# A change to a kernel

A Trainium2 kernel in Tile for eight cores. Each change is traced through the code before it is run; then its result is given, and at the end why.

## The inputs

From the reference program:

~~~python
D_MODEL = 1024
BATCH = 1
SEQ = 2048
DEPTH = 1
DEC_BATCH = 1
DEC_SEQ = 2048
PAST_LEN = 128
HEAD_DIM = 64
N_HEADS = 8
N_KV_HEADS = 2
Q_PER_KV = N_HEADS // N_KV_HEADS
ATTN_WIDTH = N_HEADS * HEAD_DIM
KV_WIDTH = N_KV_HEADS * HEAD_DIM
N_FGROUPS = 8
FGROUP_DIM = 64
F_WIDTH = N_FGROUPS * FGROUP_DIM
MIX_WIDTH = ATTN_WIDTH + F_WIDTH
IN_WIDTH = ATTN_WIDTH + 2 * KV_WIDTH + ATTN_WIDTH + F_WIDTH + F_WIDTH
PLE_DIM = 256
GRID_W = 64
Q_BLOCK = 128
ROPE_THETA = 10000.0
EPS = 1e-6
kernel_name = "hybrid_gqa_fnet_encoder"
_drawn_inputs = setup_float32
def setup_float32(seed: int = 0) -> dict:
    key = jax.random.key(0)
    ks = jax.random.split(key, 16)
    f32 = jnp.float32
    nrm = lambda k, shape, s: jax.random.normal(k, shape, f32) * s
    return {
        "x_prompt": nrm(ks[0], (BATCH, SEQ, D_MODEL), 1.0),
        "x_sample": nrm(ks[1], (DEC_BATCH, DEC_SEQ, D_MODEL), 1.0),
        "p_prompt": nrm(ks[2], (DEPTH, BATCH, SEQ, PLE_DIM), 1.0),
        "p_sample": nrm(ks[3], (DEPTH, DEC_BATCH, DEC_SEQ, PLE_DIM), 1.0),
        "g_norm": 1.0 + nrm(ks[4], (DEPTH, D_MODEL), 0.02),
        "w_in": nrm(ks[5], (DEPTH, D_MODEL, IN_WIDTH), D_MODEL ** -0.5),
        "g_q": 1.0 + nrm(ks[6], (DEPTH, HEAD_DIM), 0.02),
        "g_k": 1.0 + nrm(ks[7], (DEPTH, HEAD_DIM), 0.02),
        "w_fmix": nrm(ks[8], (DEPTH, N_FGROUPS, FGROUP_DIM, FGROUP_DIM), FGROUP_DIM ** -0.5),
        "w_out": nrm(ks[9], (DEPTH, MIX_WIDTH, D_MODEL), MIX_WIDTH ** -0.5),
        "g_ple": 1.0 + nrm(ks[10], (DEPTH, D_MODEL), 0.02),
        "w_ple_gate": nrm(ks[11], (DEPTH, D_MODEL, D_MODEL), D_MODEL ** -0.5),
        "w_ple": nrm(ks[12], (DEPTH, PLE_DIM, D_MODEL), PLE_DIM ** -0.5),
        "g_final": 1.0 + nrm(ks[13], (D_MODEL,), 0.02),
    }
def setup_float32(seed=0):
    import zlib
    import numpy as np
    out = dict(_drawn_inputs(seed))
    spreads = {}
    factors = {'g_norm': 7.738,
     'g_q': 8.0,
     'g_k': 8.0,
     'g_ple': 64.0,
     'g_final': 7.503,
     'p_prompt': 2.987,
     'p_sample': 2.979,
     'w_ple_gate': 4.461,
     'w_ple': 2.982}
    for name, (base, spread) in spreads.items():
        noise = np.random.default_rng([zlib.crc32(name.encode()), seed]).standard_normal(out[name].shape)
        drawn = base * np.exp(spread * noise) if base else spread * noise
        out[name] = __import__('jax').numpy.asarray(drawn.astype(out[name].dtype))
    for name, factor in factors.items():
        out[name] = (out[name] * factor).astype(out[name].dtype)
    return out
def setup_inputs():
    return {k: jnp.asarray(v).astype(jnp.bfloat16) for k, v in setup_float32(0).items()}
~~~

## The kernel

This version passes the check below.

~~~python
import numpy as np
import concourse.bass as bass
import concourse.tile as tile
from concourse import mybir
from concourse.libnrt import (
    TRN2_NUM_CORES_PER_NODE,
    PhysicalAddress,
    get_dma_mask_from_physical,
    logical_to_physical_core_id,
)
F16 = mybir.dt.float16
F32 = mybir.dt.float32
BF16 = mybir.dt.bfloat16
ALU = mybir.AluOpType
ACTF = mybir.ActivationFunctionType
AX = mybir.AxisListType
GROUP = [list(range(8))]
N, D, EPS = 2048, 1024, 1e-6
def input_shard_spec():
    return {}
def _tables():
    rows = N // 64
    inv = 10000.0 ** (-np.arange(16, dtype=np.float64) / 16)
    row = np.repeat(np.arange(rows), 64)[:, None] * inv[None]
    col = np.tile(np.arange(64), rows)[:, None] * inv[None]
    ang = np.concatenate([row, row, col, col], -1)
    cos, sin = np.cos(ang), np.sin(ang)
    sgn = np.where((np.arange(64) // 16) % 2 == 0, -1.0, 1.0)
    sin = sin * sgn
    rope = np.zeros((8, 128, 2, 2, 64), np.float16)
    i = np.arange(128)
    for j in range(8):
        for ab, tok in enumerate((128 * j + i, 1920 - 128 * j + i)):
            rope[j, :, ab, 0] = cos[tok]
            rope[j, :, ab, 1] = sin[tok]
    cs = np.zeros((8, 128, 8, 2, 129), np.float16)
    cx = np.zeros((8, 8, 2, 129), np.float16)
    sc = 1.0 / np.sqrt(N)
    for j in range(8):
        k = 128 * j + np.arange(129)
        for r in range(8):
            n = 128 * r + i
            th = 2 * np.pi * ((n[:, None] * k[None]) % N) / N
            cs[j, :, r, 0] = np.cos(th) * sc
            cs[j, :, r, 1] = np.sin(th) * sc
            th = 2 * np.pi * (((1920 - 128 * r) * k) % N) / N
            cx[j, r, 0] = np.cos(th) * sc
            cx[j, r, 1] = np.sin(th) * sc
    ch = np.zeros((64, 3, 4, 128), np.float16)
    nq = np.zeros((64, 8, 8), np.float16)
    cp = np.arange(64)
    for s in range(4):
        for c in range(32):
            a = 2 * np.pi * ((c * cp) % 64) / 64
            ch[:, 0, s, 32 * s + c] = np.cos(a) / 16
            ch[:, 1, s, 32 * s + c] = np.sin(a) / 16
            ch[:, 2, s, 32 * s + c] = -np.sin(a) / 16
    for g in range(8):
        nq[:, g, g] = np.where(cp % 2 == 0, 1.0, -1.0) / 16
    return rope, cs, cx, ch, nq, np.eye(128, dtype=np.float16)
def _senders():
    node = TRN2_NUM_CORES_PER_NODE
    plans = []
    for parity in (0, 1):
        phys = [logical_to_physical_core_id(lg, parity, trn_type="TRN2") for lg in range(node)]
        plans.append({ps: (lg % 8, phys[lg - lg % 8], get_dma_mask_from_physical(ps, phys[lg - lg % 8])) for lg, ps in enumerate(phys)})
    return plans
def kernel(tc, ins, outs):
    nc = tc.nc
    rope_d, cs_d, cx_d, ch_d, nq_d, id_d = [nc.inline_tensor(t, name=f"tbl{i}") for i, t in enumerate(_tables())]
    xs = [ins["x_prompt"], ins["x_sample"]]
    ps = [ins["p_prompt"], ins["p_sample"]]
    w_in = ins["w_in"][0].rearrange("(a p) c -> p a c", p=128)
    j = nc.sync.partition_id()
    offs = [j * 128, j * (-128) + 1920]
    from contextlib import ExitStack
    es = ExitStack()
    with es:
        P = es.enter_context(tc.tile_pool(name="persist", bufs=1))
        DR = es.enter_context(tc.tile_pool(name="dr", bufs=1, space=bass.MemoryType.DRAM))
        PS = es.enter_context(tc.tile_pool(name="ps", bufs=1, space=bass.MemoryType.PSUM))
        WK = es.enter_context(tc.tile_pool(name="wk", bufs=2))
        S1 = es.enter_context(tc.tile_pool(name="s1", bufs=1))
        W1 = es.enter_context(tc.tile_pool(name="w1", bufs=2))
        def misc(shape, dt=F32):
            return PS.tile(shape, dt, tag="m", bufs=1, name="m")
        def big(shape, dt=F32):
            return PS.tile(shape, dt, tag="S", bufs=3, name="S")
        us = S1.tile([128, 4, 1024], F16, tag="a1", name="us")
        ueo = S1.tile([128, 2, 8, 2, 128], F16, tag="a2", name="ueo")
        ue, uo = ueo[:, 0], ueo[:, 1]
        wf = S1.tile([128, 8, 512], BF16, tag="b1", name="wf")
        wfc = S1.tile([128, 8, 520], F16, tag="b2", name="wfc")
        wkv = S1.tile([128, 8, 256], BF16, tag="c", name="wkv")
        wq = S1.tile([128, 8, 512], BF16, tag="q", name="wq")
        uT = S1.tile([128, 8, 512], F16, tag="u", name="uT")
        wga = S1.tile([128, 8, 512], BF16, tag="ga", name="wga")
        wgf = S1.tile([128, 8, 512], BF16, tag="gf", name="wgf")
        ident = P.tile([128, 128], F16, name="ident")
        nc.scalar.dma_start(out=ident[:], in_=id_d[:, :])
        gn = P.tile([128, 8], BF16, name="gn")
        wfm = P.tile([64, 8, 64], BF16, name="wfm")
        cht = S1.tile([64, 3, 4, 128], F16, tag="d", name="cht")
        nqt = P.tile([64, 8, 8], F16, name="nqt")
        nc.scalar.dma_start(out=gn[:], in_=ins["g_norm"][0].rearrange("(a p) -> p a", p=128))
        xr = P.tile([128, 4, 1024], BF16, name="xr")
        for s in range(2):
            for ab in range(2):
                nc.sync.dma_start(out=xr[:, s * 2 + ab], in_=xs[s][0, bass.ds(offs[ab], 128), :])
        nc.sync.dma_start(out=wkv[:], in_=w_in[:, :, 512:768])
        rope = S1.tile([128, 2, 2, 64], F16, name="rope")
        nc.sync.dma_start(out=rope[:], in_=rope_d[bass.ds(j, 1)].rearrange("o p a b c -> (o p) a b c"))
        gqk = P.tile([128, 2, 64], BF16, name="gqk")
        nc.gpsimd.dma_start(out=gqk[:, 0], in_=ins["g_q"][0].partition_broadcast(128))
        nc.gpsimd.dma_start(out=gqk[:, 1], in_=ins["g_k"][0].partition_broadcast(128))
        nc.sync.dma_start(out=wf[:], in_=w_in[:, :, 1280:1792])
        nc.sync.dma_start(out=wq[:], in_=w_in[:, :, 0:512])
        pT = P.tile([128, 2, 512], BF16, name="pT")
        for s in range(2):
            for ab in range(2):
                b = s * 2 + ab
                nc.sync.dma_start_transpose(out=pT[:, :, b * 128:(b + 1) * 128], in_=ps[s][0, 0, bass.ds(offs[ab], 128), :])
        nc.sync.dma_start(out=wga[:], in_=w_in[:, :, 768:1280])
        gple = P.tile([128, 8], BF16, name="gple")
        cst = P.tile([128, 8, 2, 129], F16, name="cst")
        cxt = P.tile([8, 2, 129], F16, name="cxt")
        mhalf = P.tile([128, 16], F32, name="mhalf")
        nc.gpsimd.memset(mhalf[:], -0.5)
        mone = P.tile([128, 16], F32, name="mone")
        nc.gpsimd.memset(mone[:], -1.0)
        kvs = S1.tile([128, 2, 516], F16, name="kvs")
        kva = [P.tile([128, 8, 516], F16, tag=f"kva{s}", name=f"kva{s}") for s in range(2)]
        ksw = [P.tile([128, 8, 256], F16, tag=f"ksw{s}", name=f"ksw{s}") for s in range(2)]
        gs = S1.tile([128, 2, 520], F16, name="gs")
        gall = [P.tile([128, 8, 520], F16, tag=f"gall{s}", name=f"gall{s}") for s in range(2)]
        vview = kvs[:, :, 256:516].rearrange("p s (b k c) -> p s b k c", b=2, k=2)
        for s in range(2):
            nc.gpsimd.memset(vview[:, s, :, :, 64:65], 2.0)
        wv = wf[:].rearrange("p a (g c) -> p a g c", g=8)
        cosv = wfc[:, :, 0:256].rearrange("p a (g c) -> p a g c", g=8)
        sinv = wfc[:, :, 264:520].rearrange("p a (g c) -> p a g c", g=8)
        nc.gpsimd.memset(sinv[:, :, :, 0:1], 0.0)
        nc.gpsimd.dma_start(out=wfm[:], in_=ins["w_fmix"][0].rearrange("g c d -> c g d"))
        nc.gpsimd.dma_start(out=nqt[:], in_=nq_d[:, :, :])
        ones = S1.tile([128, 512], BF16, name="ones")
        nc.vector.memset(ones[:], 0.0)
        gn32 = P.tile([128, 8], F32, name="gn32")
        nc.vector.tensor_copy(out=gn32[:], in_=gn[:])
        warm = P.tile([128, 8], F32, name="warm")
        nc.scalar.activation(out=warm[:], in_=mhalf[:, 0:8], func=ACTF.Exp)
        qz = P.tile([128, 8, 512], F16, tag="qz", name="qz")
        region = tc.manual_schedule(engines={mybir.EngineType.PE, mybir.EngineType.DVE, mybir.EngineType.Activation, mybir.EngineType.Pool, mybir.EngineType.SP})
        region.__enter__()
        wup = misc([128, 512])
        for _ in range(24):
            nc.tensor.matmul(wup[:], lhsT=ones[:, 0:128], rhs=ones[:], start=True, stop=True)
        ssx = P.tile([128, 4], F32, name="ssx")
        m4 = P.tile([128, 4], F32, name="m4")
        r4 = P.tile([128, 4], F32, name="r4")
        jx = S1.tile([128, 1024], BF16, tag="d", name="jx")
        def square(b, eng):
            if eng is nc.scalar:
                nc.scalar.activation(out=jx[:], in_=xr[:, b], func=ACTF.Square, accum_out=ssx[:, b:b + 1])
            else:
                nc.vector.scalar_tensor_tensor(out=us[:, b], in0=xr[:, b], scalar=1.0, in1=xr[:, b], op0=ALU.mult, op1=ALU.mult, accum_out=ssx[:, b:b + 1])
        def rnorm(s):
            c = slice(2 * s, 2 * s + 2)
            nc.vector.tensor_scalar(out=m4[:, c], in0=ssx[:, c], scalar1=1.0 / D, scalar2=EPS, op0=ALU.mult, op1=ALU.add)
            nc.gpsimd.tensor_tensor(out=r4[:, c], in0=m4[:, c], in1=mhalf[:, 0:2], op=ALU.pow)
        def scale(s):
            for b in (2 * s, 2 * s + 1):
                nc.vector.tensor_scalar(out=us[:, b], in0=xr[:, b], scalar1=r4[:, b:b + 1], scalar2=None, op0=ALU.mult)
        pxs = {}
        def trans(s):
            px = big([128, 8, 2, 128], F16)
            for ab in range(2):
                for a in range(8):
                    nc.tensor.transpose(px[:, a, ab], us[:, 2 * s + ab, a * 128:(a + 1) * 128], ident[:])
            pxs[s] = px
        def evac(s):
            px = pxs[s]
            for a in range(8):
                o, i = uT[:, a, s * 256:(s + 1) * 256], px[:, a].rearrange("p b t -> p (b t)")
                if a >= 4:
                    nc.scalar.activation(out=o, in_=i, func=ACTF.Copy, scale=gn32[:, a:a + 1])
                else:
                    nc.vector.tensor_scalar(out=o, in0=i, scalar1=gn32[:, a:a + 1], scalar2=None, op0=ALU.mult)
        tab = S1.tile([128, 2, 2, 2, 64], F16, name="tab")
        v = lambda a: a.rearrange("p (k h c) -> p k h c", k=2, h=2)
        def tabs(t):
            for ab in range(2):
                nc.vector.tensor_tensor(out=tab[:, t, ab, 0], in0=rope[:, ab, 0], in1=gqk[:, t], op=ALU.mult)
                nc.vector.tensor_tensor(out=v(tab[:, t, ab, 1]), in0=v(rope[:, ab, 1]), in1=v(gqk[:, t])[:, :, ::-1], op=ALU.mult)
        pks = {}
        def kvmm(s):
            pk = big([128, 2, 256])
            for ab in range(2):
                for a in range(8):
                    nc.tensor.matmul(pk[:, ab], lhsT=uT[:, a, s * 256 + ab * 128:s * 256 + ab * 128 + 128], rhs=wkv[:, a], start=a == 0, stop=a == 7)
            pks[s] = pk
        rot = lambda a: a.rearrange("p n (k h c) -> p n k h c", k=2, h=2)[:, :, :, ::-1]
        kst = {}
        def kcopy(s):
            kr = W1.tile([128, 4, 64], F16, tag="kr", name="kr")
            nc.scalar.copy(out=kr[:].rearrange("p (b h) c -> p b (h c)", b=2), in_=pks[s][:, :, 0:128])
            nc.scalar.copy(out=vview[:, s, :, :, 0:64], in_=pks[s][:, :, 128:256].rearrange("p b (h c) -> p b h c", h=2))
            kst[s] = kr
        def knorm(s):
            kr = kst[s]
            sq = W1.tile([128, 4, 64], BF16, tag="ksq", bufs=1, name="ksq")
            nc.vector.tensor_tensor(out=sq[:], in0=kr[:], in1=kr[:], op=ALU.mult)
            ss = W1.tile([128, 4], F32, tag="kss", name="kss")
            nc.vector.tensor_reduce(out=ss[:], in_=sq[:], axis=AX.X, op=ALU.add)
            nc.vector.tensor_scalar(out=ss[:], in0=ss[:], scalar1=1.0 / 64, scalar2=EPS, op0=ALU.mult, op1=ALU.add)
            rs = W1.tile([128, 4], F32, tag="krs", name="krs")
            nc.gpsimd.tensor_tensor(out=rs[:], in0=ss[:], in1=mhalf[:, 0:4], op=ALU.pow)
            kst[s] = kr, rs
        def krope(s):
            kr, rs = kst[s]
            kt1 = W1.tile([128, 4, 64], F16, tag="kt1", name="kt1")
            kt2 = W1.tile([128, 4, 64], F16, tag="kt2", bufs=1, name="kt2")
            for ab in range(2):
                bs = slice(ab * 2, ab * 2 + 2)
                nc.vector.tensor_tensor(out=kt1[:, bs], in0=kr[:, bs], in1=tab[:, 1, ab, 0].unsqueeze(1).to_broadcast([128, 2, 64]), op=ALU.mult)
                nc.vector.tensor_tensor(out=rot(kt2[:, bs])[:, :, :, ::-1], in0=rot(kr[:, bs]), in1=v(tab[:, 1, ab, 1]).unsqueeze(1).to_broadcast([128, 2, 2, 2, 16]), op=ALU.mult)
            nc.vector.tensor_tensor(out=kt1[:], in0=kt1[:], in1=kt2[:], op=ALU.add)
            kst[s] = kt1, rs
        def kmul(s):
            kt1, rs = kst[s]
            kn = W1.tile([128, 4, 64], F16, tag="kn", name="kn")
            nc.vector.tensor_tensor(out=kn[:], in0=kt1[:], in1=rs[:].unsqueeze(2).to_broadcast([128, 4, 64]), op=ALU.mult)
            kst[s] = kn
        def ktr(s):
            kn = kst[s]
            pt = misc([128, 2, 128], F16)
            for b in range(2):
                nc.tensor.transpose(pt[:, b], kn[:, b * 2:b * 2 + 2].rearrange("p h c -> p (h c)"), ident[:])
            nc.vector.tensor_copy(out=kvs[:, s, 0:256].rearrange("p (b t) -> p b t", b=2), in_=pt[:])
        def fold_w(aa, e):
            for a in aa:
                e.tensor_tensor(out=cosv[:, a, :, 1:32], in0=wv[:, a, :, 1:32], in1=wv[:, a, :, 63:32:-1], op=ALU.add)
                e.tensor_tensor(out=sinv[:, a, :, 1:32], in0=wv[:, a, :, 1:32], in1=wv[:, a, :, 63:32:-1], op=ALU.subtract)
        def fold_u(s):
            A = uT[:, :, s * 256:s * 256 + 128]
            B = uT[:, :, s * 256 + 128:s * 256 + 256]
            nc.vector.tensor_tensor(out=ue[:, :, s, 1:128], in0=A[:, :, 1:128], in1=B[:, :, 127:0:-1], op=ALU.add)
            nc.vector.tensor_tensor(out=uo[:, :, s, 1:128], in0=A[:, :, 1:128], in1=B[:, :, 127:0:-1], op=ALU.subtract)
            nc.vector.tensor_copy(out=ue[:, :, s, 0:1], in_=A[:, :, 0:1])
            nc.vector.tensor_copy(out=uo[:, :, s, 0:1], in_=A[:, :, 0:1])
        def gmm(s):
            pg = big([128, 2, 512])
            for t, (u_, lo, n_) in enumerate(((ue, 0, 264), (uo, 264, 256))):
                for a in range(8):
                    nc.tensor.matmul(pg[:, t, 0:n_], lhsT=u_[:, a, s], rhs=wfc[:, a, lo:lo + n_], start=a == 0, stop=a == 7)
            for t, (lo, n_) in enumerate(((0, 264), (264, 256))):
                nc.scalar.copy(out=gs[:, s, lo:lo + n_], in_=pg[:, t, 0:n_])
        gx = S1.tile([2, 520], F16, name="gx")
        def gxmm():
            px = big([2, 2, 512])
            for t, (lo, n_) in enumerate(((0, 264), (264, 256))):
                for a in range(8):
                    nc.tensor.matmul(px[:, t, 0:n_], lhsT=uT[:, a, 128::256], rhs=wfc[:, a, lo:lo + n_], start=a == 0, stop=a == 7)
            for t, (lo, n_) in enumerate(((0, 264), (264, 256))):
                c = nc.scalar.copy(out=gx[:, lo:lo + n_], in_=px[:, t, 0:n_])
            return c
        def q(b, pq):
            for a in range(8):
                nc.tensor.matmul(pq[:], lhsT=uT[:, a, b * 128:(b + 1) * 128], rhs=wq[:, a], start=a == 0, stop=a == 7)
                if a % 2:
                    yield 526
            yield "E"
            qr = W1.tile([128, 8, 64], F16, tag="qr", name="qr")
            qsq = W1.tile([128, 8, 64], F32, tag="qsq", bufs=1, name="qsq")
            nc.scalar.copy(out=qr[:], in_=pq[:].rearrange("p (h c) -> p h c", h=8))
            yield "E"
            nc.scalar.activation(out=qsq[:], in_=qr[:], func=ACTF.Square)
            yield "E"
            qss = W1.tile([128, 8], F32, tag="qss", name="qss")
            nc.vector.tensor_reduce(out=qss[:], in_=qsq[:], axis=AX.X, op=ALU.add)
            nc.vector.tensor_scalar(out=qss[:], in0=qss[:], scalar1=64 * EPS, scalar2=None, op0=ALU.add)
            qrs = W1.tile([128, 8], F32, tag="qrs", name="qrs")
            nc.gpsimd.tensor_tensor(out=qrs[:], in0=qss[:], in1=mhalf[:, 0:8], op=ALU.pow)
            yield "E"
            qt1 = W1.tile([128, 8, 64], F16, tag="qt1", bufs=1, name="qt1")
            qt2 = W1.tile([128, 8, 64], F16, tag="qt2", bufs=1, name="qt2")
            nc.vector.tensor_tensor(out=qt1[:], in0=qr[:], in1=tab[:, 0, b % 2, 0].unsqueeze(1).to_broadcast([128, 8, 64]), op=ALU.mult)
            yield "E"
            nc.vector.tensor_tensor(out=rot(qt2[:])[:, :, :, ::-1], in0=rot(qr[:]), in1=v(tab[:, 0, b % 2, 1]).unsqueeze(1).to_broadcast([128, 8, 2, 2, 16]), op=ALU.mult)
            nc.vector.tensor_tensor(out=qt1[:], in0=qt1[:], in1=qt2[:], op=ALU.add)
            yield "E"
            qn = W1.tile([128, 4, 2, 64], F16, tag="qn", bufs=1, name="qn")
            for kv in range(2):
                if kv == 1:
                    yield "E"
                nc.vector.tensor_tensor(out=qn[:, :, kv], in0=qt1[:, kv * 4:kv * 4 + 4], in1=qrs[:, kv * 4:kv * 4 + 4].unsqueeze(2).to_broadcast([128, 4, 64]), op=ALU.mult)
            yield (1,)
            pt = misc([128, 8, 128], F16)
            for h in range(8):
                for d in range(2):
                    nc.tensor.transpose(pt[d * 64:d * 64 + 64, h], qn[:, h % 4, h // 4], ident[:])
            yield "E"
            nc.vector.tensor_copy(out=qz[:, :, b * 128:(b + 1) * 128], in_=pt[:])
        wc = P.tile([128, 3, 4, 128], F16, name="wc")
        wn = P.tile([8, 4, 128], F16, name="wn")
        mixT = P.tile([128, 8, 512], F16, name="mixT")
        def fprep():
            for t in range(4):
                n_ = 128 if t < 3 else 8
                pw = misc([128, 8, 64])
                for g in range(8):
                    nc.tensor.matmul(pw[0:n_, g], lhsT=cht[:, t, g % 4] if t < 3 else nqt[:, g], rhs=wfm[:, g], start=True, stop=True)
                yield "E"
                nc.scalar.copy(out=wc[:, t] if t < 3 else wn[:], in_=pw[0:n_].rearrange("p (a g) c -> p a (g c)", a=4))
                yield (1,)
        def run(gen):
            for _ in gen:
                pass
        square(0, nc.scalar)
        square(1, nc.vector)
        rnorm(0)
        square(2, nc.scalar)
        square(3, nc.vector)
        rnorm(1)
        scale(0)
        trans(0)
        tabs(1)
        scale(1)
        evac(0)
        trans(1)
        kvmm(0)
        tabs(0)
        evac(1)
        kvmm(1)
        kcopy(0)
        kcopy(1)
        fold_w((5, 6, 7), nc.gpsimd)
        fold_w((0, 1, 2, 3), nc.vector)
        nc.vector.tensor_copy(out=cosv[:, :, :, 0], in_=wv[:, :, :, 0])
        nc.vector.tensor_copy(out=wfc[:, :, 256:264], in_=wv[:, :, :, 32])
        knorm(0)
        krope(0)
        knorm(1)
        kmul(0)
        q0 = q(0, big([128, 512]))
        for _ in range(6):
            next(q0)
        ktr(0)
        krope(1)
        kmul(1)
        ktr(1)
        gxd = DR.tile([8, 2, 520], F16, name="gxd")
        nc.sync.dma_start(out=cht[:], in_=ch_d[:, :, :, :])
        nc.sync.dma_start(out=cst[:], in_=cs_d[bass.ds(j, 1)].rearrange("o p r t k -> (o p) r t k"))
        nc.sync.dma_start(out=cxt[:], in_=cx_d[bass.ds(j, 1)].rearrange("o r t k -> (o r) t k"))
        with tc.collective(replica_groups=GROUP, shared_outs=[kva[0][:], kva[1][:], gall[0][:], gall[1][:], gxd[:]], sems=5) as cc:
            incs = []
            def bc(i, dst, src, pat):
                incs.append(cc.remote_dma_broadcast_einops(dst[:], src, remote_sem=cc.sems[i], repeat=pat))
            bc(0, kva[0], kvs[:, 0], "R p f -> S p R f")
            bc(1, kva[1], kvs[:, 1], "R p f -> S p R f")
            fold_w((4,), nc.vector)
            next(q0)
            gxmm()
            bc(2, gxd, gx[:], "R p f -> S R p f")
            fold_u(0)
            next(q0)
            next(q0)
            next(q0)
            fold_u(1)
            next(q0)
            next(q0)
            gmm(0)
            bc(3, gall[0], gs[:, 0], "R p f -> S p R f")
            next(q0)
            gmm(1)
            bc(4, gall[1], gs[:, 1], "R p f -> S p R f")
            run(q0)
            fp = fprep()
            next(fp)
            next(fp)
            for i, dst in enumerate((kva[0], kva[1], gxd, gall[0], gall[1])):
                cc.wait_inc(cc.sems[i], incs[i], acquire=[dst[:]])
        gxa = P.tile([8, 2, 520], F16, name="gxa")
        for g in range(2):
            nc.sync.dma_start(out=ksw[0][64 * g:64 * g + 64], in_=kva[0][64 - 64 * g:128 - 64 * g, :, 0:256])
        loads = [
            lambda: nc.sync.dma_start(out=wgf[:, 0:4], in_=w_in[:, 0:4, 1792:2304]),
            lambda: nc.sync.dma_start(out=wgf[:, 4:8], in_=w_in[:, 4:8, 1792:2304]),
            lambda: nc.sync.dma_start(out=gxa[:], in_=gxd[:]),
            lambda: nc.sync.dma_start(out=ksw[1][0:64], in_=kva[1][64:128, :, 0:256]),
            lambda: nc.sync.dma_start(out=ksw[1][64:128], in_=kva[1][0:64, :, 0:256]),
            lambda: nc.sync.dma_start(out=gple[:], in_=ins["g_ple"][0].rearrange("(a p) -> p a", p=128)),
        ]
        gas = P.tile([128, 4, 512], F16, tag="gas", name="gas")
        gfs = P.tile([128, 4, 512], F16, tag="gfs", name="gfs")
        def silu2(pp, dst):
            th = WK.tile([128, 512], F16, tag="th", name="th")
            raw = WK.tile([128, 512], F16, tag="raw", name="raw")
            yield "E"
            nc.scalar.copy(out=raw[:], in_=pp[:])
            yield "E"
            nc.scalar.activation(out=th[:], in_=raw[:], func=ACTF.Tanh, scale=0.5)
            nc.gpsimd.tensor_tensor(out=th[:], in0=th[:], in1=raw[:], op=ALU.mult)
            nc.gpsimd.tensor_tensor(out=dst, in0=th[:], in1=raw[:], op=ALU.add)
        def ga(b):
            pp = (big if late[0] else misc)([128, 512])
            for a in range(8):
                nc.tensor.matmul(pp[:], lhsT=uT[:, a, b * 128:(b + 1) * 128], rhs=wga[:, a], start=a == 0, stop=a == 7)
                if a % 2:
                    yield 526
            yield from silu2(pp, gas[:, b])
        def gf(g):
            pp = (big if late[0] else misc)([128, 512])
            for a in range(8):
                nc.tensor.matmul(pp[:], lhsT=wgf[:, a, g * 128:(g + 1) * 128], rhs=uT[:, a], start=a == 0, stop=a == 7)
                if a % 2:
                    yield 526
            yield from silu2(pp, gfs[:, g])
        def dft(s):
            ut = WK.tile([128, 5, 129], F16, tag="ut", name="ut")
            for ms in (((0, 0, 128, 0), (1, 128, 128, 0), (2, 256, 8, 0)), ((3, 264, 128, 1), (4, 392, 128, 1))):
                pu = (big if late[0] else misc)([128, 3, 129])
                for m, lo, n_, cs_ in ms:
                    o = pu[0:n_, m % 3]
                    for r in range(8):
                        nc.tensor.matmul(o, lhsT=gall[s][:, r, lo:lo + n_], rhs=cst[:, r, cs_], start=r == 0, stop=False)
                    nc.tensor.matmul(o, lhsT=gxa[:, s, lo:lo + n_], rhs=cxt[:, cs_], start=False, stop=True)
                    yield 650
                yield "E"
                m0 = ms[0][0]
                nc.scalar.copy(out=ut[:, m0:m0 + 2], in_=pu[:, m0 % 3:m0 % 3 + 2])
                if m0 == 0:
                    nc.scalar.copy(out=ut[0:8, 2], in_=pu[0:8, 2])
                yield (2,)
            for g2 in range(2):
                pm = (big if late[0] else misc)([128, 2, 256])
                for gi in range(2):
                    g = g2 * 2 + gi
                    for ab in range(2):
                        kk = slice(0, 128) if ab == 0 else slice(128, 0, -1)
                        o = pm[:, gi, ab * 128:(ab + 1) * 128]
                        nc.tensor.matmul(o, lhsT=wc[:, 0, g], rhs=ut[:, g // 2, kk], start=True, stop=False)
                        nc.tensor.matmul(o, lhsT=wc[:, 2 - ab, g], rhs=ut[:, 3 + g // 2, kk], start=False, stop=False)
                        nc.tensor.matmul(o, lhsT=wn[:, g], rhs=ut[0:8, 2, kk], start=False, stop=True)
                    yield 450
                yield "E"
                g = 4 + g2 * 2
                nc.vector.tensor_tensor(out=mixT[:, g:g + 2, s * 256:(s + 1) * 256], in0=pm[:], in1=gfs[:, g2 * 2:g2 * 2 + 2, s * 256:(s + 1) * 256], op=ALU.mult)
                yield (2,)
        late = [False]
        thin = [False]
        negm = P.tile([128, 4, 8, 2], F32, name="negm")
        heads = [0, 4, 1, 5, 2, 6, 3, 7]
        groups = [heads[0:2], heads[2:3], heads[3:5], heads[5:6], heads[6:8]]
        ats = {}
        def combine(b, gi, O):
            grp = groups[gi]
            nh = len(grp)
            i0 = heads.index(grp[0])
            at = ats[b]
            Ob = WK.tile([128, nh, 2, 65], F32, tag=f"Ob{nh}", name="Ob")
            nc.scalar.copy(out=Ob[:], in_=O)
            w = WK.tile([128, nh, 4], F32, tag=f"w{nh}", name="w")
            nc.scalar.activation(out=w[:, :, 1], in_=wd[:, b, i0:i0 + nh], func=ACTF.Exp)
            nc.gpsimd.tensor_tensor(out=Ob[:, :, 0], in0=Ob[:, :, 0], in1=w[:, :, 1:2].to_broadcast([128, nh, 65]), op=ALU.mult)
            nc.gpsimd.tensor_tensor(out=Ob[:, :, 0], in0=Ob[:, :, 0], in1=Ob[:, :, 1], op=ALU.add)
            nc.gpsimd.tensor_tensor(out=w[:, :, 2], in0=Ob[:, :, 0, 64], in1=mone[:, 0:nh], op=ALU.pow)
            nc.gpsimd.tensor_tensor(out=Ob[:, :, 1, 0:64], in0=Ob[:, :, 0, 0:64], in1=w[:, :, 2:3].to_broadcast([128, nh, 64]), op=ALU.mult)
            for hi, h in enumerate(grp):
                nc.gpsimd.tensor_tensor(out=at[:, h * 64:(h + 1) * 64], in0=Ob[:, hi, 1, 0:64], in1=gas[:, b, h * 64:(h + 1) * 64], op=ALU.mult)
        def mixt(b):
            pt = (big if late[0] else misc)([128, 4, 128], F16)
            for i in range(4):
                nc.tensor.transpose(pt[:, i], ats[b][:, i * 128:(i + 1) * 128], ident[:])
            yield "E"
            nc.vector.tensor_copy(out=mixT[:, 0:4, b * 128:(b + 1) * 128], in_=pt[:])
        wd = P.tile([128, 4, 8], F32, name="wd")
        Oall = PS.tile([128, 3, 2, 65], F32, tag="O", bufs=1, name="O")
        units = [(b, gi, hi, h, hf) for b in range(4) for gi, grp in enumerate(groups) for hi, h in enumerate(grp) for hf in range(2)]
        Os = {}
        prts = {}
        pend = []
        LAG, EARLY = 7, 5
        F2 = {}
        Ss = {}
        def qk(u):
            b, gi, hi, h, hf = units[u]
            s, kv = b // 2, h // 4
            S = big([128, 1024])
            for c in (0, 1) * (2 if thin[0] else 1):
                r0 = hf * 4 + c * 2
                half = (kv + c) % 2 if u >= EARLY else kv
                rows = slice(half * 64, half * 64 + 64)
                src = (kva if half == kv else ksw)[s]
                nc.tensor.matmul(S[:, c * 512:(c + 1) * 512].rearrange("p (r t) -> p r t", r=2), lhsT=qz[rows, h, b * 128:(b + 1) * 128], rhs=src[rows, r0:r0 + 2, 0:256], start=True, stop=True)
            Ss[u] = S
        def mx(u):
            b, gi, hi, h, hf = units[u]
            i = heads.index(h)
            S = Ss[u]
            nm = negm[:, b, i, hf:hf + 1]
            nc.vector.tensor_reduce(out=nm, in_=S[:], axis=AX.X, op=ALU.max, negate=True)
            if hf == 1:
                nc.vector.tensor_tensor(out=nm, in0=nm, in1=negm[:, b, i, 0:1], op=ALU.min)
                nc.gpsimd.tensor_tensor(out=wd[:, b, i:i + 1], in0=nm, in1=negm[:, b, i, 0:1], op=ALU.subtract)
            Ss[u] = S, nm
        def ex(u):
            S, nm = Ss.pop(u)
            pr = WK.tile([128, 1024], F16, tag="pr", bufs=4, name="pr")
            nc.scalar.activation(out=pr[:], in_=S[:], func=ACTF.Exp, bias=nm, scale=1.0)
            prT = WK.tile([128, 8, 128], F16, tag="prT", bufs=5, name="prT")
            nc.sync.dma_start_transpose(out=prT[:], in_=pr[:])
            prts[u] = prT
        def pv(u):
            b, gi, hi, h, hf = units[u]
            s, kv = b // 2, h // 4
            nh = len(groups[gi])
            if hi == 0 and hf == 0:
                if gi == 0:
                    ats[b] = WK.tile([128, 512], F16, tag="at", name="at")
                Os[b, gi] = Oall[:, 0:2] if nh == 2 else Oall[:, 2:3]
            O = Os[b, gi]
            prT = prts.pop(u)
            for t in range(8):
                r, t2 = hf * 4 + t // 2, t % 2
                v0 = 256 + t2 * 130 + kv * 65
                nc.tensor.matmul(O[:, hi, hf], lhsT=prT[:, t], rhs=kva[s][:, r, v0:v0 + 65], start=t == 0, stop=t == 7)
            if hi == nh - 1 and hf == 1:
                combine(b, gi, O)
                if gi == len(groups) - 1:
                    pend.append((u + LAG + 4, mixt(b)))
        w_o = ins["w_out"][0].rearrange("(a p) c -> p a c", p=128)
        w_g = ins["w_ple_gate"][0].rearrange("(a p) c -> p a c", p=128)
        def get(n, shape, dt, tag):
            F2[n] = S1.tile(shape, dt, tag=tag, name=n)
            return F2[n]
        get("wo0", [128, 4, 1024], BF16, "a1")
        get("wo1", [128, 4, 1024], BF16, "a2")
        get("wg0", [128, 4, 1024], BF16, "b1")
        get("wg1", [128, 4, 1024], BF16, "b2")
        get("wple", [128, 2, 1024], BF16, "c")
        get("gfin", [128, 1024], BF16, "d")
        F2["wo"] = [F2[f"wo{a // 4}"][:, a % 4] for a in range(8)]
        F2["wg"] = [F2[f"wg{a // 4}"][:, a % 4] for a in range(8)]
        for n_, src in (("wo", w_o), ("wg", w_g)):
            for a in range(0, 8, 2):
                loads.append(lambda n_=n_, src=src, a=a: nc.sync.dma_start(out=F2[f"{n_}{a // 4}"][:, a % 4:a % 4 + 2], in_=src[:, a:a + 2]))
            if n_ == "wo":
                loads.append(lambda: nc.sync.dma_start(out=F2["wple"][:], in_=ins["w_ple"][0].rearrange("(a p) c -> p a c", p=128)))
        loads.append(lambda: nc.sync.dma_start(out=F2["gfin"][:], in_=ins["g_final"][:].partition_broadcast(128)))
        def open2():
            get("pl", [128, 4, 1024], F16, "q")
            get("yb", [128, 4, 1024], BF16, "u")
            get("hy", [128, 4, 1024], F16, "ga")
            get("tj", [128, 4, 1024], F16, "gf")
            return
            yield
        def open3():
            F2["h"] = P.tile([128, 4, 1024], F16, tag="gall0", name="h4")
            return
            yield
        halves = [slice(0, 512), slice(512, 1024)]
        def ple(b):
            for hs in halves:
                pp = (big if late[0] else misc)([128, 512])
                for a in range(2):
                    nc.tensor.matmul(pp[:], lhsT=pT[:, a, b * 128:(b + 1) * 128], rhs=F2["wple"][:, a, hs], start=a == 0, stop=a == 1)
                nc.scalar.activation(out=F2["pl"][:, b, hs], in_=pp[:], func=ACTF.Copy, scale=0.5)
                yield 526
        def rstd(ss, c, tag):
            v_ = WK.tile([128, 1], F32, tag=tag + "v", name="rv")
            nc.gpsimd.tensor_scalar(out=v_[:], in0=ss[:], scalar1=c * 4096.0 / D, scalar2=c * EPS, op0=ALU.mult, op1=ALU.add)
            r_ = WK.tile([128, 1], F32, tag=tag + "r", name="rr")
            nc.gpsimd.tensor_tensor(out=r_[:], in0=v_[:], in1=mhalf[:, 0:1], op=ALU.pow)
            return r_
        hts, r1s, r2s, ys, hTs = {}, {}, {}, {}, {}
        def half_psum(late):
            return [None, None]
        def outp(b, late):
            wo = F2["wo"]
            tk = slice(b * 128, (b + 1) * 128)
            h = F2["h"][:, b]
            ss = WK.tile([128, 1], F32, tag="hss", name="hss")
            phs = half_psum(late)
            for i, hs in enumerate(halves):
                o = (big if late else misc)([128, 512])[:]
                for n_, a in enumerate((4, 5, 6, 7, 0, 1, 2, 3)):
                    nc.tensor.matmul(o, lhsT=mixT[:, a, tk], rhs=wo[a][:, hs], start=a == 4, stop=a == 3)
                    if n_ % 2:
                        yield 526
                nc.vector.tensor_tensor(out=h[:, hs], in0=o, in1=xr[:, b, hs], op=ALU.add)
            jk = F2["tj"][:, 2 + b % 2]
            nc.scalar.activation(out=jk, in_=h, func=ACTF.Square, scale=1.0 / 64, accum_out=ss[:])
            r1s[b] = rstd(ss, 4.0, "a")
            hts[b] = h
        def trh(b):
            h = hts[b]
            hT = F2["hy"][:, b % 2].rearrange("p (a t) -> p a t", a=8)
            pt = big([128, 8, 128], F16)
            for i in range(8):
                nc.tensor.transpose(pt[:, i], h[:, i * 128:(i + 1) * 128], ident[:])
            for i4 in range(2):
                nc.vector.tensor_tensor(out=hT[:, i4 * 4:i4 * 4 + 4], in0=pt[:, i4 * 4:i4 * 4 + 4], in1=gple[:, i4 * 4:i4 * 4 + 4].unsqueeze(2).to_broadcast([128, 4, 128]), op=ALU.mult)
            hTs[b] = hT
        def gate(b, late):
            wg, pl = F2["wg"], F2["pl"]
            h, hT = hts[b], hTs[b]
            y = F2["hy"][:, 2 + b % 2]
            th = F2["tj"][:, b % 2]
            jk = F2["tj"][:, 2 + b % 2]
            ss2 = WK.tile([128, 2], F32, tag="yss", name="yss")
            v_ = WK.tile([128, 2], F32, tag="bv", name="bv")
            nc.vector.tensor_tensor(out=h, in0=h, in1=pl[:, b], op=ALU.add)
            def stat(q_):
                hs = halves[q_]
                nc.scalar.activation(out=jk[:, hs], in_=y[:, hs], func=ACTF.Square, scale=1.0 / 64, accum_out=ss2[:, q_:q_ + 1])
                nc.gpsimd.tensor_scalar(out=v_[:, q_:q_ + 1], in0=ss2[:, q_:q_ + 1], scalar1=4096.0 / D, scalar2=EPS if q_ == 0 else v_[:, 0:1], op0=ALU.mult, op1=ALU.add)
            for q_, hs in enumerate(halves):
                o = (big if late else misc)([128, 512])[:]
                for a in range(8):
                    nc.tensor.matmul(o, lhsT=hT[:, a], rhs=wg[a][:, hs], start=a == 0, stop=a == 7)
                    if a % 2:
                        yield 526
                nc.scalar.activation(out=th[:, hs], in_=o, func=ACTF.Tanh, scale=r1s[b][:])
                if q_ == 1:
                    stat(0)
                nc.vector.tensor_tensor(out=y[:, hs], in0=th[:, hs], in1=pl[:, b, hs], op=ALU.mult)
                nc.vector.tensor_tensor(out=y[:, hs], in0=y[:, hs], in1=h[:, hs], op=ALU.add)
                if q_ == 1:
                    stat(1)
                nc.vector.tensor_tensor(out=th[:, hs], in0=y[:, hs], in1=F2["gfin"][:, hs], op=ALU.mult)
            r_ = WK.tile([128, 1], F32, tag="br", name="rr")
            nc.gpsimd.tensor_tensor(out=r_[:], in0=v_[:, 1:2], in1=mhalf[:, 0:1], op=ALU.pow)
            r2s[b] = r_
            ys[b] = th
        def ybo(b):
            nc.vector.tensor_scalar(out=F2["yb"][:, b], in0=ys[b], scalar1=r2s[b][:], scalar2=None, op0=ALU.mult)
        DONE = object()
        queue = [ga(0), ("q", 1), fp, ga(1), ("q", 2), ga(2), ("q", 3), ga(3)] + [gf(g) for g in range(4)] + [open2(), dft(0), dft(1), open3()] + [ple(b) for b in range(4)]
        cur, credit, hold = None, 0, 0
        post = []
        for u in range(64 + LAG):
            if u < 64:
                qk(u)
            if u >= LAG:
                pv(u - LAG)
            if u == 63:
                late[0] = True
            if u == 64:
                queue.append(outp(0, True))
            credit = min(credit, 0) + (0 if u < 1 else 1052)
            used = False
            npost = []
            while credit > 0 and (u >= hold or late[0]):
                if cur is None:
                    due = [p for p in pend if p[0] <= u]
                    if due:
                        pend.remove(due[0])
                        cur = due[0][1]
                    elif queue:
                        cur = queue.pop(0)
                        if isinstance(cur, tuple):
                            cur = q(cur[1], misc([128, 512]))
                    else:
                        break
                c = next(cur, DONE)
                if c is DONE:
                    cur = None
                elif isinstance(c, tuple):
                    pend.append((u + c[0], cur))
                    cur = None
                elif c == "E":
                    npost.append(cur)
                    cur = None
                    hold = u + 2
                    used = True
                    if not late[0]:
                        break
                else:
                    used = True
                    credit -= c
            thin[0] = u < 64 and not used
            if u < 64:
                mx(u)
            if 1 <= u <= 64:
                ex(u - 1)
                if u >= 2 and u % 2 == 0 and loads:
                    loads.pop(0)()
            todo, post = post + npost, []
            for g_ in todo:
                c = next(g_, DONE)
                if c == "E":
                    post.append(g_)
                elif isinstance(c, tuple):
                    pend.append((u + c[0], g_))
                elif c is not DONE:
                    pend.append((u + 1, g_))
        print("left", len(queue), len(loads), [p[0] for p in pend], len(post))
        for g_ in post + ([cur] if cur else []) + [p[1] for p in pend if p[1] not in post] + queue:
            run(g_)
        land = [[], [], [], []]
        def landing(b, pool, n_, tag, bufs=1):
            land[b].append(pool.tile([128, n_, 1024], BF16, tag=tag, bufs=bufs, name="land"))
        for t in range(7):
            landing(0, WK, 1, "prT" if t < 5 else "pr", 5 if t < 5 else 4)
        landing(1, P, 4, "kva0")
        landing(1, P, 3, "kva1")
        landing(2, P, 4, "gall1")
        landing(2, P, 3, "qz")
        for tag, n_ in (("ksw0", 2), ("ksw1", 2), ("gas", 2), ("gfs", 1)):
            landing(3, P, n_, tag)
        slots = [[t[:, i] for t in ts for i in range(t.shape[1])] for ts in land]
        every = [t[:] for ts in land for t in ts]
        plans = _senders()
        node = TRN2_NUM_CORES_PER_NODE
        alike = plans[0] == plans[1]
        yb = F2["yb"]
        jj = nc.sync.partition_id()
        with tc.collective(replica_groups=GROUP, shared_outs=every, sems=5) as cc:
            def send(b):
                cuts = halves if b == 3 else [slice(0, 1024)]
                for arm in tc.SwitchCoreId([mybir.EngineType.Pool], n=node if alike else 4 * node):
                    pl_ = plans[arm.node_id_4 & 1]
                    rank, dst, mask = pl_[arm.pa.phys]
                    if rank == 0 and b == 0:
                        cc.wait_entry_barrier(synchronizes=every)
                    for i, hs in enumerate(cuts):
                        if rank == 0:
                            total = sum(bin(m_).count("1") for r_, d_, m_ in pl_.values() if d_ == arm.pa.phys and r_ != 0)
                            cc.wait_inc(cc.sems[b + i], total, acquire=[t[:, :, hs] for t in land[b]])
                        else:
                            pa = PhysicalAddress.from_phys(dst)
                            cc.remote_dma(slots[b][rank - 1 if b % 2 == 0 else 7 - rank][:, hs], yb[:, b, hs], remote_sem=cc.sems[b + i], pid=pa.pnc, routing_id=pa.rid, dma_engine_mask=mask)
                s, ab = b // 2, b % 2
                r0 = 0 if ab == 0 else 1920
                nc.sync.dma_start(out=outs[s][0, r0:r0 + 128, :], in_=yb[:, b])
                with tc.If(jj == 0):
                    for hs in cuts:
                        r0 = 128 if ab == 0 else 1024
                        for t in land[b]:
                            n_ = 128 * t.shape[1]
                            nc.sync.dma_start(out=outs[s][0, r0:r0 + n_, hs].rearrange("(r p) c -> p r c", p=128), in_=t[:, :, hs])
                            r0 += n_
            def step(gen):
                for _ in range(4):
                    next(gen)
                return gen
            for b in range(3):
                o = step(outp(b + 1, True))
                trh(b)
                run(o)
                if b < 2:
                    run(gate(b, True))
                    ybo(b)
                    send(b)
            g2 = step(gate(2, True))
            trh(3)
            run(g2)
            ybo(2)
            send(2)
            run(gate(3, True))
            ybo(3)
            send(3)
        region.__exit__(None, None, None)
~~~

## The check

Each version is built for the chip and then run in the instruction-level simulator with its race detector on. The run must end, and the outputs must be finite and agree with the reference within bounds. A version can fail by a data race, a semaphore race, a deadlock, NaN or inf, wrong values, a read of memory that it has not written, or a refusal by the build. The simulator fills memory that was never written with NaN and refuses most reads of bytes that still belong to an earlier tile. Tile gives a tile its slot at its first write; tiles of one tag take their slots in the order in which the code first writes them, while other ready work may be reordered; a deadlock over slots is found when the kernel is built. The race detector takes semaphore waits and drains, with what follows from them, as order. Queue order serves between TensorE's matmuls and transposes, except in the row-tile case below; on another engine it does not order a compute instruction's write after an earlier compute instruction's read, whatever the distance. It also counts as data races, when nothing orders them, two engines on one PSUM bank and 32-partition quadrant, reads included; two matmuls from different row tiles of one tiling mode into one bank and quadrant; and two Pool instructions in which different Q7 cores both read or both write the same 16 partitions, the cores being counted from each operand's start partition. A wait on an engine's compute instruction covers its earlier compute instructions. Most reads of SBUF or PSUM bytes last written under another tensor's name are refused, padding included.

## Change 1, to the kernel above

~~~diff
--- before.py
+++ after.py
@@ -360,7 +360,12 @@
             bc(1, kva[1], kvs[:, 1], "R p f -> S p R f")
             fold_w((4,), nc.vector)
             next(q0)
+            fp = fprep()
+            next(fp)
+            next(fp)
             gxmm()
+            next(fp)
+            next(fp)
             bc(2, gxd, gx[:], "R p f -> S R p f")
             fold_u(0)
             next(q0)
@@ -370,12 +375,13 @@
             next(q0)
             next(q0)
             gmm(0)
+            next(fp)
+            next(fp)
             bc(3, gall[0], gs[:, 0], "R p f -> S p R f")
             next(q0)
             gmm(1)
             bc(4, gall[1], gs[:, 1], "R p f -> S p R f")
             run(q0)
-            fp = fprep()
             next(fp)
             next(fp)
             for i, dst in enumerate((kva[0], kva[1], gxd, gall[0], gall[1])):
@@ -636,7 +642,7 @@
         def ybo(b):
             nc.vector.tensor_scalar(out=F2["yb"][:, b], in0=ys[b], scalar1=r2s[b][:], scalar2=None, op0=ALU.mult)
         DONE = object()
-        queue = [ga(0), ("q", 1), fp, ga(1), ("q", 2), ga(2), ("q", 3), ga(3)] + [gf(g) for g in range(4)] + [open2(), dft(0), dft(1), open3()] + [ple(b) for b in range(4)]
+        queue = [("q", 1), ga(0), ("q", 2), ga(1), ga(2), ("q", 3), ga(3)] + [gf(g) for g in range(4)] + [open2(), dft(0), dft(1), open3()] + [ple(b) for b in range(4)]
         cur, credit, hold = None, 0, 0
         post = []
         for u in range(64 + LAG):
~~~

### Trace

1. The diff in order:
 - Hunk 1 creates `fp = fprep()` before `gxmm()`, with two `next(fp)` before it and two after. It touches PSUM tag "m" (one slot), `cht`, `wfm`, `wc`, and tag "S" through `gxmm`.
 - Hunk 2 puts two `next(fp)` after `gmm(0)` and keeps two after `run(q0)`; the old creation line goes.
 - Hunk 3 drops `fp` from `queue` and reorders it to q1, ga0, q2, ga1, ga2, q3, ga3.

2. Is `fprep` finished by eight steps? Each t yields "E" after the matmuls and `(1,)` after `nc.scalar.copy`. Steps 1-2 fill `wc[:, 0]`, 3-4 `wc[:, 1]`, 5-6 `wc[:, 2]`, 7-8 `wn`. The eighth emits the copy into `wn` before yielding. Nothing remains for the queue to run.

3. Are its sources written in time? `wfm` and `nqt` are loaded before the region. `cht` shares tag "d" with `jx`, but `nc.sync.dma_start(out=cht[:]...)` comes after both ScalarE squares and before the collective opens, so first-write order is `jx`, `cht`, `gfin`. That load waits on no collective. The early matmuls wait for its semaphore.

4. Can the single "m" slot jam? Its users now run: `ktr(1)`'s `pt` (copied by VectorE), pw0, pw1, pw2, each copied by ScalarE in the paired step, then `q0`'s `pt` inside `run(q0)`, then pw3. By q0's count, six steps precede the collective and six more reach `(1,)`, so its `misc` comes only in `run(q0)`. No two live "m" tiles overlap. Each `pw` is 8*64*4 = 2048 bytes, one bank; its eight matmuls are closed groups of one row tile. The Trainium skill's PSUM page says `first_mm` clears bits and not data, so unaccumulated neighbours survive.

5. Does `gas[:, 0]` exist before `combine(0,0)`, now that q1 goes first? First trips:
 - u=1,2: q1's eight matmuls.
 - u=3: "E", `hold`=5, `qr` copy.
 - u=4: q1's Square.
 - u=5,6: ga(0)'s matmuls; its "m" slot was freed by the copy at u=3.
 - u=7: ga(0) "E", raw copy.
 - u=8: Tanh and both Pool operations, the last of which writes `gas[:, 0]`.
 `pv(3)`, the first with hi=1 and hf=1, runs at u=10. The write precedes the read by two trips.

6. Is qz block 1 ready for `qk(16)`? q1 takes qt2 at u=7, qn at u=8 and u=9, and parks as (10, q1). q2 holds `cur` at u=9,10 and gives "E" at u=11. At u=13 the due q1 transposes and its qz copy is emitted. That is three trips early.

7. Could q2 take one-slot `qn` before q1 transposes it? q2 does Square at u=12, sums at 13, qt1 at 14, qt2 at 15, qn at 16. q1's transposes are at 13, and its last qt1 read is at 9. No cycle. `qr` and `qrs` have two slots; q2 reuses q0's.

8. Middle trips: ga(1) matmuls at 15-16 and `gas[:, 1]` at 18, needed at 26; q2's qz copy at 19, needed at 32; ga(2) done at 24; q3's matmuls at 25-26; mixt(0) at 29; ga(3) done at 34; q3's qz copy at 35, needed at 48. All precede their readers.

9. Tail: gf(0) starts at 37, gf(1) at 41, mixt(1) at 45, gf(2) at 47, gf(3) at 51, ending at 54, so gfs is whole before dft(0) at 55. Its `pm` comes at 63, after `late` is set; it takes the slot of S61, whose `ex(61)` was emitted at 62. dft(1)'s `pu` takes S62's slot, whose `ex(62)` is emitted later in that trip. Is that a cycle? `ex(62)` needs mx(62), already emitted, and a `pr` slot freed through pv(53), emitted at 60. No ScalarE operation placed before it reads `pu`, so it closes.

10. Does an inline ple activation block an `ex`? ple(0) starts at 66, after `ex(63)` at 64; its "S" slot was read by VectorE at 63. ple(3) and outp(0) are drained after dft(1) and mixt(3), so mixT is complete for outp(0). `open3` reuses gall0, whose last reader was dft(0) at 60-61.

11. Do the loads into reused tags still fit? gfin goes out at u=32, long after `fprep`'s last `cht` read. `pl` over wq is first written at 66, after q3 at 26.

12. Riskiest is the read of `gas[:, 0]` at u=10; the write at u=8 in `silu2` closes it. No fault stands, so the forecast is a pass.

Verdict before the run: it passes the check (chance of passing: 92 in 100).

### Result

The version passed the check.

## Why change 1 passed

A near version read memory that it had not written, or went out of bounds:

~~~text
concourse.bass_interp.WorkerFailure: Worker process crashed during simulation: 1 (exit code 1), 2 (exit code 1), 3 (exit code 1), 4 (exit code 1), 5 (exit code 1), 6 (exit code 1), 7 (exit code 1), 8 (exit code 1)
Worker 1 raised RuntimeError: Attempt to read data for sbuf tensor qz_174 (id: 40) accessed memory that's uninitialized
(The other workers' errors are in this exception's `raised`, and on stderr.)
~~~

From that version to this one:

~~~diff
--- before.py
+++ after.py
@@ -643,5 +643,5 @@
             nc.vector.tensor_scalar(out=F2["yb"][:, b], in0=ys[b], scalar1=r2s[b][:], scalar2=None, op0=ALU.mult)
         DONE = object()
-        queue = [ga(0), ("q", 1), ga(1), ("q", 2), ga(2), ("q", 3), ga(3)] + [gf(g) for g in range(4)] + [open2(), dft(0), dft(1), open3()] + [ple(b) for b in range(4)]
+        queue = [("q", 1), ga(0), ("q", 2), ga(1), ga(2), ("q", 3), ga(3)] + [gf(g) for g in range(4)] + [open2(), dft(0), dft(1), open3()] + [ple(b) for b in range(4)]
         cur, credit, hold = None, 0, 0
         post = []
~~~

The place most easily broken is block 1 of `qz`. `qk(16)`, the first unit with b=1, reads it at the start of trip 16, and only q1's `nc.vector.tensor_copy(out=qz[:, :, b * 128:(b + 1) * 128], in_=pt[:])` writes it.

With `("q", 1)` first, q1's matmuls fall in trips 1 and 2, its "E" in 3, the last `qn` write in 9. It parks as (10, q1). q2 holds `cur` in 9 and 10 and gives "E" in 11, so q1 resumes in 13 and its copy is emitted there, three trips early.

In the near version `ga(0)` takes trips 1 to 3, so q1's matmuls fall in 5 and 6, its last `qn` write in 13, and it parks as (14, q1). q2 was popped in 13 and ends with `hold = u + 2` in 15. q1 resumes in 17, after `qk(16)`. The message names uninitialized `qz` and prints no block, but by the recount only block 1 is read before its copy is emitted: q2's copy falls in 23, before `qk(32)`, and q3's in 35, before `qk(48)`.

The kernel before the change also had `ga(0)` first, but `fp` came between q1 and q2. Its "E" in 13 left trip 15 free for q1. The rule, from code and message: the first read must be emitted after its write.

`gas[:, 0]`, now later, is written in 8 and read by `pv(3)` in 10.

On a chip. No chip run of this version is shown, and a pass in the simulator leaves that open.

The trace in hindsight. The forecast was right. Step 6 decided it: q1's copy in trip 13 against `qk(16)`, and the recount agrees. Step 5 closes the opposite risk, `gas[:, 0]` in 8 before 10.

Step 10 is false in "last reader was dft(0) at 60-61": after mixt(2) takes trip 58, both remaining `gall[0]` matmul sets are emitted in 60, and 61 gives only "E" and the copy out of `pu`. The conclusion about `open3` stands.

Step 4 is false in "so its `misc` comes only in `run(q0)`". Seven `next(q0)` calls, not six, stand in the collective before `run(q0)`, and the seventh, after `bc(3, ...)`, takes q0's `pt` and emits its transposes; `run(q0)` emits only the copy. The order on the "m" slot is still pw2, `pt`, pw3, so its conclusion stands.

The other trip numbers recount correctly, among them `gfin` in 32, `pm` in 63 and `ple(0)` in 66. The pass settles, for the simulator, the slot questions of steps 4, 7 and 9. The trace did not note that the removed `fp` had acted as a spacer.

To carry over. When an item is removed from or moved in a queue that parks generators, recount the trip in which each parked one resumes, with `cur` and `hold` included, and compare it with the first trip that reads its output.
